# A change to a kernel

A Trainium2 kernel in raw Bass for eight cores. Each change is traced through the code before it is run; then its result is given, and at the end why.

## The inputs

From the reference program:

~~~python
D_MODEL = 1024
BATCH = 16
SEQ = 2048
DEPTH = 1
CHUNK = 64
MLSTM_HEADS = 4
MLSTM_HEAD_DIM = 256
MLSTM_DIM = MLSTM_HEADS * MLSTM_HEAD_DIM
FOX_HEADS = 16
FOX_HEAD_DIM = 64
FOX_DIM = FOX_HEADS * FOX_HEAD_DIM
Q_BLOCK = 128
FFN_DIM = 2816
CONV_WIDTH = 3
EPS = 1e-6
IN_SPLITS = (MLSTM_DIM, MLSTM_DIM, MLSTM_DIM, MLSTM_DIM, MLSTM_HEADS, MLSTM_HEADS,
             FOX_DIM, FOX_DIM, FOX_DIM, FOX_HEADS, D_MODEL, D_MODEL)
IN_COLS = sum(IN_SPLITS)
def setup_inputs(seed: int = 0) -> dict:
    key = jax.random.key(seed)
    ks = jax.random.split(key, 24)
    def nrm(k, shape, scale):
        return jax.random.normal(k, shape, jnp.float32) * scale
    L = DEPTH
    return {
        "x": nrm(ks[0], (BATCH, SEQ, D_MODEL), 1.0),
        "c": nrm(ks[1], (BATCH, D_MODEL), 1.0),
        "w_ada": nrm(ks[2], (L, D_MODEL, 6 * D_MODEL), 0.02),
        "b_ada": nrm(ks[3], (L, 6 * D_MODEL), 0.01),
        "norm1_w": 1.0 + nrm(ks[4], (L, D_MODEL), 0.02),
        "w_in": nrm(ks[5], (L, D_MODEL, IN_COLS), D_MODEL ** -0.5),
        "b_mlstm_i": nrm(ks[6], (L, MLSTM_HEADS), 0.1),
        "b_mlstm_f": jnp.linspace(3.0, 6.0, MLSTM_HEADS, dtype=jnp.float32) + nrm(ks[7], (L, MLSTM_HEADS), 0.1),
        "mlstm_norm_w": 1.0 + nrm(ks[8], (L, MLSTM_DIM), 0.02),
        "b_fox_f": jnp.linspace(1.0, 5.0, FOX_HEADS, dtype=jnp.float32) + nrm(ks[9], (L, FOX_HEADS), 0.1),
        "fox_q_norm_w": 1.0 + nrm(ks[10], (L, FOX_HEAD_DIM), 0.02),
        "fox_k_norm_w": 1.0 + nrm(ks[11], (L, FOX_HEAD_DIM), 0.02),
        "w_branch_mlstm": nrm(ks[12], (L, MLSTM_DIM, D_MODEL), MLSTM_DIM ** -0.5),
        "w_branch_fox": nrm(ks[13], (L, FOX_DIM, D_MODEL), FOX_DIM ** -0.5),
        "w_out": nrm(ks[14], (L, D_MODEL, D_MODEL), D_MODEL ** -0.5),
        "norm2_w": 1.0 + nrm(ks[15], (L, D_MODEL), 0.02),
        "w_up": nrm(ks[16], (L, D_MODEL, 2 * FFN_DIM), D_MODEL ** -0.5),
        "conv_w": nrm(ks[17], (L, CONV_WIDTH, 2 * FFN_DIM), CONV_WIDTH ** -0.5),
        "conv_b": nrm(ks[18], (L, 2 * FFN_DIM), 0.01),
        "w_down": nrm(ks[19], (L, FFN_DIM, D_MODEL), FFN_DIM ** -0.5),
    }
~~~

## The kernel

This version passes the check below. Parts that the changes do not touch are left out, as marked.

~~~python
import contextlib
import itertools
import numpy as np
import concourse.bass as bass
import concourse.mybir as mybir
from concourse.bass_utils import run_bass_kernel_spmd
F32 = mybir.dt.float32
BF16 = mybir.dt.bfloat16
AF = mybir.ActivationFunctionType
ALU = mybir.AluOpType
NCORES = 8
S = 2048
NB = 16
D = 1024
KC = 8
# ... lines 16 to 18 left out
O_MQ, O_MK, O_MV, O_MO, O_MI, O_MF = 0, 1024, 2048, 3072, 4096, 4100
O_FQ, O_FK, O_FV, O_FF, O_GA, O_GB = 4104, 5128, 6152, 7176, 7192, 8216
H_ = 4
B2, H4, P8, J16 = range(2), range(4), range(8), range(NB)
# ... lines 23 to 45 left out
        self.at = {k: i + 1 for i, k in enumerate(keys)}
# ... lines 47 to 49 left out
class Landed:
    def __init__(self, nc, st, name, per=1):
        self.h = st.enter_context(nc.semaphore(name))
        self.per = per
    def nth(self, n):
        return 16 * self.per * n
def prod(*a):
    return list(itertools.product(*a))
def build_program():
    nc = bass.Bass("TRN2", target_bir_lowering=False)
    def din(name, shape):
        return nc.dram_tensor(name, list(shape), F32, kind="ExternalInput").ap()
# ... lines 62 to 77 left out
    w_up = din("w_up", [D, 2 * FF])
    convT = din("convT", [128, 44, 3])
    convbT = din("convbT", [128, 44])
    w_down = din("w_down", [FF, D])
# ... lines 82 to 87 stand in the diff
    w_bf_v = w_bf.rearrange("(k p) n -> p k n", p=128)
    w_out_v = w_out.rearrange("(k p) n -> p k n", p=128)
    w_up_v = w_up.rearrange("(k p) n -> p k n", p=128)
    w_down_v = w_down.rearrange("(k p) n -> p k n", p=128)
    with contextlib.ExitStack() as st0:
        def SB(st, name, shape, dt):
            return st.enter_context(nc.sbuf_tensor(name, list(shape), dt))
        bkp = [st0.enter_context(nc.psum_tensor(f"bkp{i}", [128, 1024], F32)) for i in range(4)]
        bk = [bkp[i // 2][:, (i % 2) * 512:(i % 2 + 1) * 512] for i in range(8)]
        def bkb(i):
            return bk[i][:].bitcast(BF16)
        ident_bf = SB(st0, "ident_bf", [128, 128], BF16)
        ident_f = SB(st0, "ident_f", [128, 128], F32)
        maskb = SB(st0, "maskb", [128, 128], BF16)
        mask01 = SB(st0, "mask01", [128, 128], F32)
        bdones = SB(st0, "bdones", [128, 128], BF16)
        sel = SB(st0, "sel", [4, 512], F32)
        tmpc = SB(st0, "tmpc", [128, 512], F32)
        cT_sb = SB(st0, "cT_sb", [128, KC, 2], F32)
        sc = SB(st0, "sc", [128, KC, 2], BF16)
        badaT = SB(st0, "badaT", [128, 48], F32)
        n1w = SB(st0, "n1w", [128, KC], F32)
        n2w = SB(st0, "n2w", [128, KC], F32)
        mnw = SB(st0, "mnw", [128, KC], F32)
        bi = SB(st0, "bi", [4, 1], F32)
        nbf20 = SB(st0, "nbf20", [20, 1], F32)
        fqw_s = SB(st0, "fqw_s", [128, 1], F32)
        fkw_s = SB(st0, "fkw_s", [128, 1], F32)
        convw = SB(st0, "convw", [128, 44, 3], F32)
        convb = SB(st0, "convb", [128, 44], F32)
        adaT = SB(st0, "adaT", [128, 48, 2], F32)
# ... lines 119 to 126 stand in the diff
        with contextlib.ExitStack() as st:
            wk = SB(st, "wk", [128, KC, 256], BF16)
            wq = SB(st, "wq", [128, KC, 256], BF16)
            wv = SB(st, "wv", [128, KC, 256], BF16)
# ... lines 131 to 141 left out
        SB(st0, "hold", [128, 6144], BF16)
# ... lines 143 to 147 left out
        with contextlib.ExitStack() as st:
            xs[0] = [SB(st, f"xs0{i}", [128, D], F32) for i in range(3)]
            norm_bufs(st, "a", 0, NB)
            ones = [SB(st, f"ones{i}", [3, S], BF16) for i in range(2)]
        with contextlib.ExitStack() as st:
            ipre = SB(st, "ipre", [4, S], F32)
            spl = SB(st, "spl", [20, S], F32)
            negF = SB(st, "negF", [20, S], F32)
            Am = SB(st, "Am", [4, S], F32)
        st2 = contextlib.ExitStack()
        hmT = SB(st2, "hmT", [128, KC, S], BF16)
        with contextlib.ExitStack() as st:
            Grow = SB(st, "Grow", [4, S + 1], F32)
            A_tm = SB(st, "A_tm", [128, 64], F32)
            X_tm = SB(st, "X_tm", [128, 64], F32)
            GB = SB(st, "GB", [128, H_, 17], F32)
# ... lines 164 to 168 left out
            with contextlib.ExitStack() as stg:
                NP_ = SB(stg, "NP", [20, 3, S], BF16)
            qT1 = SB(st, "qT1", [128, 2, S], BF16)
            ktm1 = SB(st, "ktm1", [128, NB, 256], BF16)
            vA1 = SB(st, "vA1", [128, NB, 258], BF16)
            STb1 = SB(st, "STb1", [128, S], BF16)
# ... lines 175 to 180 left out
            DTa = SB(st, "DTa", [128, S], F32)
            Eba = SB(st, "Eba", [128, S], F32)
            ktm = [SB(st, "ktm0", [128, NB, 256], BF16), ktm1]
            vA = [SB(st, "vA0", [128, NB, 258], BF16), vA1]
# ... lines 185 to 190 stand in the diff
            qaug1 = [SB(st, f"qaug1{i}", [128, S], BF16) for i in range(2)]
            kaug1 = [SB(st, f"kaug1{i}", [128, S], BF16) for i in range(2)]
            vaug1 = SB(st, "vaug1", [128, NB, 3, 64], BF16)
            pT = [SB(st, f"pT{i}", [128, 1024], BF16) for i in range(3)]
# ... lines 195 to 198 left out
            qaug = [[SB(st, f"qaug0{i}", [128, S], BF16) for i in range(2)], qaug1]
            kaug = [[SB(st, f"kaug0{i}", [128, S], BF16) for i in range(2)], kaug1]
# ... lines 201 to 239 left out
        SS, MD, M2, VAR, FAC = range(5)
        w5src = {"bm": (w_bm_v, 0), "bf": (w_bf_v, 0), "ga": (w_in_v, O_GA), "gb": (w_in_v, O_GB)}
        def sig(name, keys):
            return Sig(nc, st0, name, keys)
# ... lines 244 to 250 stand in the diff
        l_ar = [landed(f"l_ar{i}") for i in range(4)]
        s_sc = sig("s_sc", ["sc"])
        s_ada = sig("s_ada", ["first"] + [*range(8)])
        s_adaT = sig("s_adaT", ["s0", "s1", "a0", "a1", "g0", "g1", "g2", "g3", "r0", "r1"])
        l_xs = {b: [landed(f"l_xs{b}{i}") for i in range(3)] for b in B2}
        l_xr = [landed(f"l_xr{i}") for i in range(2)]
        l_st1 = [landed(f"l_st1{i}") for i in range(3)]
# ... lines 258 to 263 left out
        s_evA = sig("s_evA", nkeys)
        s_evB = sig("s_evB", nkeys)
        s_pr2 = sig("s_pr2", prod(B2, J16))
        s_x1m = sig("s_x1m", prod(B2, J16))
# ... lines 268 to 278 stand in the diff
        l_mw = {n: landed(f"l_m{n}") for n in "qkv"}
# ... lines 280 to 286 stand in the diff
        s_mpj = sig("s_mpj", prod(B2, H4, range(24)))
        s_mev = sig("s_mev", prod(B2, H4, range(24)))
        s_kt = sig("s_kt", ht4)
        s_kte = sig("s_kte", ht4)
        s_sco = sig("s_sco", ht4)
        s_STb = sig("s_STb", ht4)
        s_qE = sig("s_qE", ht4)
        s_upd = sig("s_upd", prod(B2, H4, range(NB - 1), range(2)))
        s_C = sig("s_C", prod(B2, H4, range(1, NB), range(2)))
        s_Cb = sig("s_Cb", prod(B2, H4, range(1, NB)))
        s_o = sig("s_o", prod(B2, H4, J16))
        s_oS = sig("s_oS", prod(B2, H4, J16))
        s_ss = sig("s_ss", prod(B2, H4, J16))
        s_den = sig("s_den", prod(B2, H4, range(4), ("m1", "md", "m2", "var")))
        s_var = sig("s_var", prod(B2, H4, range(4), ("ln", "fac")))
        s_hm = sig("s_hm", ht4)
        s_ht = sig("s_ht", ht4)
        s_hte = sig("s_hte", ht4)
# ... lines 305 to 355 left out
        def pe_program(e):
            def group(out_ap, pairs, signal=None):
                n = len(pairs)
                for i, (l, r) in enumerate(pairs):
                    m = e.matmul(out_ap, lhsT=l, rhs=r, start=(i == 0), stop=(i == n - 1))
                if signal is not None:
                    m.then_inc(signal, 1)
                return m
            def transposes(b, t, j):
# ... lines 365 to 367 left out
                for hf, cs in ((0, range(NA[t])), (1, range(NA[t], KC))):
# ... lines 369 to 371 left out
                    for i, c in enumerate(cs):
                        m = e.transpose(out=bkb(tb[hf])[:, i * 128:(i + 1) * 128], in_=xb[:, c * 128:(c + 1) * 128], identity=ident_bf[:])
                    m.then_inc(s_tp.h, 1)
            def gate_rows(b, g):
# ... lines 376 to 391 stand in the diff
                m.then_inc(s_gtp.h, 1)
                e.wait_ge(s_gd.h, s_gd[b, "X"])
                for j in range(NB):
                    m = e.transpose(out=bk[1][:, j * 4:(j + 1) * 4], in_=Xm[0:4, j * 128:(j + 1) * 128], identity=ident_f[0:4, 0:4])
                m.then_inc(s_gtp.h, 1)
                for h in H4:
                    m = group(bk[2][:, h * 17:(h + 1) * 17], [(sel[0:4, h * 128:(h + 1) * 128], Grow[0:4, 0:S + 1:128])])
                m.then_inc(s_gtp.h, 1)
            def prep(b, n):
                sl = n % 2
                def proj(pj, w_, c, t):
                    if pj >= 2:
                        e.wait_ge(s_mev.h, s_mev[b, n, pj - 2])
                    elif n >= 1:
                        e.wait_ge(s_mev.h, s_mev[b, n - 1, 22 + pj])
                    for k in range(KC):
                        m = e.matmul(bk[6 + pj % 2], lhsT=w_[:, k, c * 128:(c + 1) * 128], rhs=hT[:, k, t * 512:(t + 1) * 512], start=(k == 0), stop=(k == KC - 1))
# ... lines 409 to 412 left out
                def proj_v(pj, j2):
                    e.wait_ge(s_mev.h, s_mev[b, n, pj - 2])
                    for jj in range(2):
                        j = j2 * 2 + jj
                        m = group(bk[6 + pj % 2][:, jj * 256:(jj + 1) * 256], [(hT[:, k, j * 128:(j + 1) * 128], wv[:, k, :]) for k in range(KC)])
# ... lines 418 to 420 left out
                    yield
                for t in range(4):
                    if t == 0:
                        e.wait_ge(l_mw["k"].h, l_mw["k"].nth(4 * b + n + 1))
# ... lines 425 to 435 stand in the diff
                    yield from proj(8 + 2 * t, wq, 0, t)
# ... lines 437 to 446 stand in the diff
                            m = e.transpose(out=bkb(4)[:, jj * 256 + c * 128:jj * 256 + (c + 1) * 128], in_=kT[:, c, j * 128:(j + 1) * 128], identity=ident_bf[:])
                    m.then_inc(s_kt.h, 1)
                    yield
# ... lines 450 to 453 left out
                    for jj in range(4):
                        js = slice((t * 4 + jj) * 128, (t * 4 + jj + 1) * 128)
                        m = group(bk[5][:, jj * 128:(jj + 1) * 128], [(kT[:, c, js], qT[sl][:, c, js]) for c in range(2)])
                    m.then_inc(s_sco.h, 1)
                    yield
                    if t == 0:
                        e.wait_ge(l_mw["v"].h, l_mw["v"].nth(4 * b + n + 1))
                    yield from proj_v(16 + 2 * t, 2 * t)
                    yield from proj_v(17 + 2 * t, 2 * t + 1)
            def heads(b, stream):
                def upd(h, j):
                    sl = h % 2
                    e.wait_ge(s_kte.h, s_kte[b, h, j // 4])
# ... lines 467 to 523 left out
            def fox(b):
                def scores(N):
# ... lines 526 to 528 left out
                    if n == n0:
                        e.wait_ge(s_fst.h, s_fst[b, p, 4 + g])
                        if g == 0:
                            e.wait_ge(l_aug[p % 2][hh].h, l_aug[p % 2][hh].nth(4 * b + p // 2 + 1))
                            e.wait_ge(l_augc[p % 2].h, l_augc[p % 2].nth(b + 1))
# ... lines 534 to 557 left out
                def project(N):
# ... lines 559 to 561 left out
                    if r < 6:
# ... lines 563 to 566 left out
                        if r == 0:
                            e.wait_ge(l_fw[l_][sl].h, l_fw[l_][sl].nth(nw))
# ... lines 569 to 585 left out
                    else:
                        if r == 6:
                            e.wait_ge(l_fw["v"][sl].h, l_fw["v"][sl].nth(nw))
# ... lines 589 to 598 left out
                for N in range(-40, 320):
# ... lines 600 to 607 left out
                    if b == 0 and N in ADA_N:
                        i = ADA_N.index(N)
                        e.wait_ge(l_ar[i].h, l_ar[i].nth(1))
# ... lines 611 to 617 left out
            def o_gate(b):
                for c in range(KC):
                    half, cl = c // 4, (c % 4) * 128
                    if b == 0 and c >= 4:
                        i = c - 4
                        e.wait_ge(l_ar[i].h, l_ar[i].nth(2))
# ... lines 624 to 626 left out
                    if c % 4 == 0:
                        e.wait_ge(l_wo[half].h, l_wo[half].nth(b + 1))
# ... lines 629 to 633 left out
            def branch(b):
                for c in range(KC):
                    c2, cl = c // 2, (c % 2) * 128
                    sl = c2 % 2
                    for t in range(4):
                        n5 = c * 4 + t
                        pb0 = (n5 % 2) * 4
                        ts_ = slice(t * 512, (t + 1) * 512)
                        for q, (nm, src) in enumerate((("bm", hmT), ("bf", hfT), ("ga", hT), ("gb", hT))):
                            if c % 2 == 0 and t == 0:
                                e.wait_ge(l_w5[nm][sl].h, l_w5[nm][sl].nth(2 * b + c2 // 2 + 1))
# ... lines 645 to 651 left out
            def out_proj(b):
# ... lines 653 to 659 left out
                e.wait_ge(l_wot.h, l_wot.nth(b + 1))
# ... lines 661 to 667 left out
            def mlp(b):
                gate_rows(b, 1)
                for half in range(2):
                    for f in range(NF):
                        u_ = half * (NF // 2) + f // 2
                        sl, fl = u_ % 2, (f % 2) * 128
                        if f % 2 == 0:
                            n = b * 11 + u_ // 2 + 1
                            e.wait_ge(l_wug[sl].h, l_wug[sl].nth(n))
                            e.wait_ge(l_wuv[sl].h, l_wuv[sl].nth(n))
# ... lines 678 to 689 left out
                    if half == 0:
                        e.wait_ge(l_wdn.h, l_wdn.nth(b + 1))
# ... lines 692 to 713 left out
            e.wait_ge(s_const.h, s_const["ones"])
            e.wait_ge(s_sc.h, 1)
            for i in range(4):
                e.wait_ge(l_wa[i].h, l_wa[i].nth(1))
# ... lines 718 to 738 left out
        def act_program(e):
            def stats(b, t, j, x_ap):
# ... lines 741 to 745 left out
                e.activation(out=stt[t, b][s2][:, 1:2], in_=stt[t, b][s2][:, 0:1], func=AF.Ln, bias=EPS, scale=1.0 / D).then_inc(s_nln.h, 1)
                e.wait_ge(s_nln.h, s_nln[b, t, j])
                e.activation(out=stt[t, b][s2][:, 2:3], in_=stt[t, b][s2][:, 1:2], func=AF.Exp, scale=-0.5).then_inc(s_nst.h, 1)
            def evac(b, t, j, aX, sh0):
                e.wait_ge(s_tp.h, s_tp[b, t, j, 0])
                tb = 4 + j % 2 if t == "a" else 6
                for c in range(NA[t]):
                    m = e.activation(out=hT[:, c, j * 128:(j + 1) * 128], in_=bkb(tb)[:, c * 128:(c + 1) * 128], func=AF.Identity,
                                     bias=adaT[:, sh0 + c, b:b + 1], scale=aX[:, c, b:b + 1])
# ... lines 755 to 766 stand in the diff
                e.activation(out=WA[:], in_=TW[:], func=AF.Exp).then_inc(s_stA.h, 1)
                e.wait_ge(s_gd.h, s_gd[b, "TD"])
                e.activation(out=DC[:], in_=TD[:], func=AF.Exp).then_inc(s_stA.h, 1)
                e.activation(out=EX[:], in_=X_tm[:].rearrange("p (j h) -> p h j", h=4), func=AF.Exp).then_inc(s_stA.h, 1)
            def prep(b, n):
                sl = n % 2
                def evac(pj, dst, scl):
                    yield
                    e.wait_ge(s_mpj.h, s_mpj[b, n, pj])
                    e.activation(out=dst, in_=bk[6 + pj % 2], func=AF.Identity, scale=scl).then_inc(s_mev.h, 1)
                    yield
                def evac_v(pj, j2):
                    yield
                    e.wait_ge(s_mpj.h, s_mpj[b, n, pj])
                    e.activation(out=vA[sl][:, j2 * 2:j2 * 2 + 2, 0:256], in_=bk[6 + pj % 2].rearrange("p (j c) -> p j c", c=256), func=AF.Identity).then_inc(s_mev.h, 1)
                    yield
                if n >= 1:
                    e.wait_ge(s_sco.h, s_sco[b, n - 1, 3])
                for t in range(4):
                    for c in range(2):
                        yield from evac(2 * t + c, kT[:, c, t * 512:(t + 1) * 512], 1.0)
# ... lines 788 to 804 stand in the diff
                        yield from evac(8 + 2 * t + c, qT[sl][:, c, t * 512:(t + 1) * 512], 1.0 / 16)
                if n == 0:
                    e.wait_ge(s_one.h, s_one[b])
                for t in range(4):
# ... lines 809 to 812 left out
            def heads(b, stream):
                def state(h, j):
# ... lines 815 to 817 left out
                    elif h >= 1:
                        e.wait_ge(s_o.h, s_o[b, h - 1, NB - 1])
                    e.activation(out=Cb[j % 2][:, :, 0:257], in_=Cf[j % 2][:], func=AF.Identity).then_inc(s_Cb.h, 1)
# ... lines 821 to 825 left out
                def factor(h, g):
# ... lines 827 to 829 left out
                    e.activation(out=sh[:, VAR, gs], in_=sh[:, VAR, gs], func=AF.Ln, scale=1.0 / 256).then_inc(s_var.h, 1)
                    e.wait_ge(s_var.h, s_var[b, h, g, "ln"])
                    e.activation(out=sh[:, FAC, gs], in_=sh[:, VAR, gs], func=AF.Exp, scale=-0.5).then_inc(s_var.h, 1)
# ... lines 833 to 849 left out
                e.wait_ge(l_np.h, l_np.nth(b + 1))
# ... lines 851 to 864 left out
            def fox(b):
                def soft(N):
# ... lines 867 to 870 left out
                    e.activation(out=pT[N % 3][:, 0:w], in_=bkp[N % 2][:, 0:w], func=AF.Exp).then_inc(s_fp.h, 1)
# ... lines 872 to 876 left out
                def root_ln(p, i):
# ... lines 878 to 880 left out
                    e.activation(out=rs[i % 2][:], in_=bk[6 + (3 * (i // 2) + i % 2) % 2], func=AF.Ln, bias=EPS, scale=1.0 / 64).then_inc(s_fln.h, 1)
                def root_exp(p, i):
                    e.wait_ge(s_fln.h, s_fln[b, p, i])
                    e.activation(out=rs[i % 2][:], in_=rs[i % 2][:], func=AF.Exp, scale=-0.5).then_inc(s_frs.h, 1)
# ... lines 885 to 912 left out
            def mlp(b):
                def first_tap(half, f, n, q, cbuf):
# ... lines 915 to 919 left out
                    e.activation(out=cbuf[f % 2][:], in_=bkp[2 * (f % 2) + q][:], func=AF.Identity, bias=convb[:, w_:w_ + 1], scale=convw[:, w_, 2:3]).then_inc(s_c.h, 1)
# ... lines 921 to 930 left out
                if b == 0:
                    for jj in range(9):
                        for j in (2 * jj, 2 * jj + 1):
                            if j < NB:
                                e.wait_ge(l_xs[1][j % 3].h, l_xs[1][j % 3].nth(j // 3 + 1))
# ... lines 936 to 938 left out
            e.wait_ge(l_small.h, l_small.nth(1))
            e.activation(out=sc[:], in_=cT_sb[:], func=AF.Silu).then_inc(s_sc.h, 1)
            for j in range(NB + 8):
                if j < NB:
                    e.wait_ge(l_xs[0][j % 3].h, l_xs[0][j % 3].nth(j // 3 + 1))
# ... lines 944 to 969 left out
        def dve_program(e):
# ... lines 971 to 977 left out
            def evac(b, t, j, aX, sh0):
                e.wait_ge(s_tp.h, s_tp[b, t, j, 1])
                tb = 6 + j % 2 if t == "a" else 7
                for i, c in enumerate(range(NA[t], KC)):
                    m = e.tensor_scalar(out=hT[:, c, j * 128:(j + 1) * 128], in0=bkb(tb)[:, i * 128:(i + 1) * 128],
                                        scalar1=aX[:, c, b:b + 1], scalar2=adaT[:, sh0 + c, b:b + 1], op0=ALU.mult, op1=ALU.add)
                m.then_inc(s_evB.h, 1)
            def gate_rows(b, g, gbc):
                for hf in range(2):
# ... lines 987 to 996 stand in the diff
                e.wait_ge(s_gd.h, s_gd[b, "G"])
                e.tensor_tensor(out=Xm[:], in0=negF[0:4, :], in1=Grow[:, 1:S + 1], op=ALU.subtract).then_inc(s_gd.h, 1)
                e.wait_ge(s_gtp.h, s_gtp[b, "A"])
                e.tensor_copy(out=A_tm[:], in_=bk[0][:, 0:64]).then_inc(s_gd.h, 1)
                e.wait_ge(s_gtp.h, s_gtp[b, "X"])
                e.tensor_scalar(out=X_tm[:], in0=bk[1][:, 0:64], scalar1=41.0, scalar2=None, op0=ALU.min).then_inc(s_gd.h, 1)
                e.wait_ge(s_gtp.h, s_gtp[b, "G"])
                e.tensor_copy(out=GB[:], in_=bk[2][:, 0:68].rearrange("p (h j) -> p h j", j=17)).then_inc(s_gd.h, 1)
                e.wait_ge(s_gd.h, s_gd[b, "GB"])
                e.tensor_tensor(out=TW[:], in0=A_tm[:].rearrange("p (j h) -> p h j", h=4), in1=GB[:, :, 1:17], op=ALU.subtract).then_inc(s_gd.h, 1)
                e.tensor_tensor(out=TD[:], in0=GB[:, :, 0:16], in1=GB[:, :, 1:17], op=ALU.subtract).then_inc(s_gd.h, 1)
                e.tensor_copy(out=NP_[:, 0, :], in_=negF[:]).then_inc(s_gd.h, 1)
                e.wait_ge(s_gd.h, s_gd[b, "n0"])
                e.tensor_tensor(out=spl[:], in0=negF[:], in1=NP_[:, 0, :], op=ALU.subtract).then_inc(s_gd.h, 1)
                e.wait_ge(s_gd.h, s_gd[b, "d0"])
                e.tensor_copy(out=NP_[:, 1, :], in_=spl[:]).then_inc(s_gd.h, 1)
                e.wait_ge(s_gd.h, s_gd[b, "n1"])
                e.tensor_tensor(out=spl[:], in0=spl[:], in1=NP_[:, 1, :], op=ALU.subtract).then_inc(s_gd.h, 1)
                e.wait_ge(s_gd.h, s_gd[b, "d1"])
                e.tensor_copy(out=NP_[:, 2, :], in_=spl[:]).then_inc(s_gd.h, 1)
            def prep(b, n):
# ... lines 1018 to 1024 left out
                for t in range(4):
                    ts_ = slice(t * 512, (t + 1) * 512)
# ... lines 1027 to 1030 left out
                    m.then_inc(s_kte.h, 1)
# ... lines 1032 to 1034 left out
                    e.tensor_tensor(out=STb[sl][:, ts_], in0=bk[5], in1=DTa[:, ts_], op=ALU.mult).then_inc(s_STb.h, 1)
                    yield
                    e.wait_ge(s_dtE.h, s_dtE[b, n, t])
# ... lines 1038 to 1042 left out
            def heads(b, stream):
                def carry(h, j):
                    for c in range(2):
# ... lines 1046 to 1053 left out
                        else:
                            e.wait_ge(s_C.h, s_C[b, h, j, c])
                            e.scalar_tensor_tensor(out=Cf[(j + 1) % 2][:, c, :], in0=Cf[j % 2][:, c, :], scalar=DC[:, h, j:j + 1], in1=bk[c][:, 0:257],
                                                   op0=ALU.mult, op1=ALU.add).then_inc(s_C.h, 1)
# ... lines 1058 to 1062 left out
                def variance(h, g):
# ... lines 1064 to 1074 left out
                    e.tensor_tensor(out=sh[:, VAR, gs], in0=sh[:, M2, gs], in1=sh[:, SS, gs], op=ALU.add).then_inc(s_den.h, 1)
# ... lines 1076 to 1084 left out
                e.wait_ge(l_np.h, l_np.nth(b + 1))
# ... lines 1086 to 1103 left out
            def fox(b):
# ... lines 1105 to 1146 left out
                for N in range(-40, 320 + 4):
# ... lines 1148 to 1150 left out
                    if b == 0 and N - 2 in ADA_N:
                        i = ADA_N.index(N - 2)
                        e.wait_ge(s_ada.h, s_ada[i])
                        if i == 0:
                            e.wait_ge(l_bg.h, l_bg.nth(1))
                        e.tensor_tensor(out=grow[:, i * 512:(i + 1) * 512], in0=bk[6 + i % 2][0:2, :], in1=grow[:, i * 512:(i + 1) * 512], op=ALU.add).then_inc(s_adaT.h, 1)
# ... lines 1157 to 1172 left out
            def o_gate(b):
# ... lines 1174 to 1179 left out
                if b == 0:
                    e.wait_ge(s_ada.h, s_ada[7])
                    psv = bk[4][:, 0:32].rearrange("p (c b) -> p c b", b=2)
                    for b_ in B2:
                        e.tensor_tensor(out=adaT[:, 24:40, b_], in0=psv[:, :, b_], in1=badaT[:, 24:40], op=ALU.add).then_inc(s_adaT.h, 1)
# ... lines 1185 to 1187 left out
            def branch(b):
                for c in range(KC):
                    for t in range(4):
# ... lines 1191 to 1197 left out
                        e.tensor_tensor(out=mgT[:, c, t * 512:(t + 1) * 512], in0=t1[i2][:], in1=t2[i2][:], op=ALU.add).then_inc(s_bt.h, 1)
            def residual(b, j):
# ... lines 1200 to 1202 left out
                if j >= 3:
                    e.wait_ge(l_st1[s3].h, l_st1[s3].nth((5 + (s3 == 0)) * b + (j - 3) // 3 + 1))
                e.tensor_tensor(out=x1[s3][:], in0=bkp[s3][:], in1=g1bc[:], op=ALU.mult).then_inc(s_x1m.h, 1)
                e.wait_ge(l_xr[sl].h, l_xr[sl].nth(n // 2 + 1))
                e.wait_ge(s_x1m.h, s_x1m[b, j])
                e.tensor_tensor(out=x1[s3][:], in0=x1[s3][:], in1=xr[sl][:], op=ALU.add).then_inc(s_x1.h, 1)
            def mlp(b):
# ... lines 1210 to 1217 left out
                def tap1(half, f, n, q, cbuf):
# ... lines 1219 to 1222 left out
                    e.scalar_tensor_tensor(out=c_[:, 1:1024], in0=ps[:, 0:1023], scalar=convw[:, w_, 1:2], in1=c_[:, 1:1024],
                                           op0=ALU.mult, op1=ALU.add).then_inc(s_t1.h, 1)
                    if half == 1:
                        e.tensor_tensor(out=c_[:, 0:1], in0=c_[:, 0:1], in1=hc[:, w_, 0:1], op=ALU.add)
                def tap0(half, f, n, q, cbuf):
# ... lines 1228 to 1231 left out
                    e.scalar_tensor_tensor(out=c_[:, 2:1024], in0=ps[:, 0:1022], scalar=convw[:, w_, 0:1], in1=c_[:, 2:1024],
                                           op0=ALU.mult, op1=ALU.add).then_inc(s_t0.h, 1)
                for half in range(2):
                    if half == 1:
# ... lines 1236 to 1239 left out
                        e.tensor_tensor(out=hc[:, :, 0], in0=hc[:, :, 0], in1=hx[:], op=ALU.add).then_inc(s_hc.h, 1)
# ... lines 1241 to 1248 left out
                    for jj in range(8):
# ... lines 1250 to 1255 left out
                        if n >= 2:
                            e.wait_ge(l_so[sl].h, l_so[sl].nth(n // 2))
                        e.tensor_tensor(out=ot[sl][:], in0=bkp[jj % (4 - 2 * half)][:], in1=g2bc[:], op=ALU.mult).then_inc(s_om.h, 1)
                        e.wait_ge(l_xq[sl].h, l_xq[sl].nth(n // 2 + 1))
                        e.wait_ge(s_om.h, s_om[b, j])
                        e.tensor_tensor(out=ot[sl][:], in0=ot[sl][:], in1=xq[sl][:], op=ALU.add).then_inc(s_ot.h, 1)
                if b == 0:
                    next_norm(8)
            e.wait_ge(l_small.h, l_small.nth(1))
# ... lines 1265 to 1270 left out
            for b in B2:
                e.tensor_tensor(out=adaT[:, 0:16, b], in0=psv[:, :, b], in1=badaT[:, 0:16], op=ALU.add).then_inc(s_adaT.h, 1)
            e.wait_ge(s_adaT.h, s_adaT["s1"])
            for b in B2:
                e.scalar_tensor_tensor(out=a1[:, :, b], in0=adaT[:, 8:16, b], scalar=1.0, in1=n1w[:], op0=ALU.add, op1=ALU.mult).then_inc(s_adaT.h, 1)
# ... lines 1276 to 1302 left out
                mlp(b)
                stage_end(e, stage_no(b, 7))
        def pool_program(e):
            def load(dst, src, sem):
# ... lines 1307 to 1312 stand in the diff
            e.wait_ge(s_const.h, s_const["ident_f"])
            e.tensor_copy(out=ident_bf[:], in_=ident_f[:]).then_inc(s_const.h, 1)
            e.affine_select(out=mask01[:], in_=tmpc[:, 0:128], pattern=[[1, 128]], compare_op=ALU.is_ge, fill=0.0, base=0, channel_multiplier=-1).then_inc(s_const.h, 1)
            e.wait_ge(s_const.h, s_const["mask01"])
            e.tensor_scalar(out=maskb[:], in0=mask01[:], scalar1=-1.0, scalar2=30000.0, op0=ALU.add, op1=ALU.mult).then_inc(s_const.h, 1)
            e.memset(bdones[:], 0.0).then_inc(s_const.h, 1)
            e.wait_ge(s_const.h, s_const["bd0"])
            e.memset(bdones[0:64, 0:64], 1.0).then_inc(s_const.h, 1)
            e.memset(bdones[64:128, 64:128], 1.0).then_inc(s_const.h, 1)
            e.affine_select(out=sel[:].rearrange("p (h j) -> p h j", j=128), in_=tmpc[0:4, :].rearrange("p (h j) -> p h j", j=128),
                            pattern=[[-1, 4], [0, 128]], compare_op=ALU.is_equal, fill=0.0, base=0, channel_multiplier=1).then_inc(s_const.h, 1)
            for i in range(2):
# ... lines 1325 to 1333 stand in the diff
            gate_and_head_weights(0)
            stage_end(e, stage_no(0, 1))
            for b in B2:
                for h in H4:
                    for t in range(4):
                        dv = DTa[:, t * 512:(t + 1) * 512].rearrange("p (j c) -> p j c", c=128)
                        e.wait_ge(s_dtD.h, s_dtD[b, h, t])
                        e.affine_select(out=dv, in_=dv, pattern=[[0, 4], [1, 128]], compare_op=ALU.is_ge, fill=0.0, base=0, channel_multiplier=-1).then_inc(s_dm.h, 1)
                    if h + 1 < 4:
                        for n, t_, o, last in (("k", wk, O_MK, 7), ("q", wq, O_MQ, 15), ("v", wv, O_MV, 23)):
                            e.wait_ge(s_mpj.h, s_mpj[b, h, last])
                            load(t_[:], w_in_v[:, :, o + 256 * (h + 1):o + 256 * (h + 1) + 256], l_mw[n])
# ... lines 1346 to 1414 left out
        def sp_program(e):
            for t_, src in ((cT_sb, cT), (badaT, b_adaT), (n1w, n1wT), (n2w, n2wT), (mnw, mnwT), (bi, b_i), (nbf20, b_f20), (fqw_s, fqw),
                            (fkw_s, fkw), (convw, convT), (convb, convbT)):
                e.dma_start(out=t_[:], in_=src).then_inc(l_small.h, 16)
            for j in range(NB):
# ... lines 1420 to 1422 left out
                if j == 2:
                    for r in range(2):
                        e.dma_start(out=grow[r:r + 1, 0:1024], in_=b_ada[2048:3072].rearrange("(o n) -> o n", o=1)).then_inc(l_bg.h, 16)
                        e.dma_start(out=grow[r:r + 1, 1024:2048], in_=b_ada[5120:6144].rearrange("(o n) -> o n", o=1)).then_inc(l_bg.h, 16)
                    e.wait_ge(s_const.h, s_const["ones"])
                    for i in range(2):
                        e.dma_start(out=one_d[i], in_=ones[i][:]).then_inc(l_one.h, 16)
# ... lines 1430 to 1435 stand in the diff
                def aug_rows(p):
                    s_ = p % 2
                    if p >= 2:
                        e.wait_ge(s_fs.h, s_fs[b, 40 * (p - 2) + 39])
                    for hh in range(2):
                        h = 2 * p + hh
                        if p < 2:
                            e.dma_start(out=qaug[s_][hh][64:67, :], in_=one_d[0]).then_inc(l_augc[s_].h, 16)
# ... lines 1444 to 1449 stand in the diff
                aug_rows(0)
                stage_end(e, stage_no(b, 2))
                for p in range(1, 8):
                    aug_rows(p)
# ... lines 1454 to 1464 left out
                for i in range(3):
                    e.wait_ge(l_st1[i].h, l_st1[i].nth((5 + (i == 0)) * (b + 1)))
# ... lines 1467 to 1484 left out
                for i in range(2):
                    e.wait_ge(l_so[i].h, l_so[i].nth(8 * (b + 1)))
# ... lines 1487 to 1539 left out
~~~

## The check

Each version is built for the chip and then run in the instruction-level simulator with its race detector on. The run must end, and the outputs must be finite and agree with the reference within bounds. A version can fail by a data race, a semaphore race, a deadlock, NaN or inf, wrong values, a read of memory that it has not written, or a refusal by the build. The simulator fills memory that was never written with NaN and refuses most reads of bytes that still belong to an earlier tile. The race detector takes semaphore waits and drains, with what follows from them, as order. Queue order serves between TensorE's matmuls and transposes, except in the row-tile case below; on another engine it does not order a compute instruction's write after an earlier compute instruction's read, whatever the distance. It also counts as data races, when nothing orders them, two engines on one PSUM bank and 32-partition quadrant, reads included; two matmuls from different row tiles of one tiling mode into one bank and quadrant; and two Pool instructions in which different Q7 cores both read or both write the same 16 partitions, the cores being counted from each operand's start partition. A wait on an engine's compute instruction covers its earlier compute instructions. Most reads of SBUF or PSUM bytes last written under another tensor's name are refused, padding included.

## Change 1, to the kernel above

~~~diff
--- before.py
+++ after.py
@@ -82,6 +82,7 @@
     out = nc.dram_tensor("out", [2, S, D], F32, kind="ExternalOutput").ap()
     np_d = nc.dram_tensor("np_d", [2, 20, 3, S], BF16).ap()
     one_d = nc.dram_tensor("one_d", [2, 3, S], BF16).ap()
+    g_d = nc.dram_tensor("g_d", [2, 4, S], F32).ap()
     w_in_v = w_in.rearrange("(k p) n -> p k n", p=128)
     w_ada_v = w_ada.rearrange("(k p) n -> p k n", p=128)
     w_bm_v = w_bm.rearrange("(k p) n -> p k n", p=128)
@@ -119,8 +120,7 @@
         a1 = SB(st0, "a1", [128, KC, 2], F32)
         a2 = SB(st0, "a2", [128, KC, 2], F32)
         grow = SB(st0, "grow", [2, 2048], F32)
-        wi = SB(st0, "wi", [128, KC, 4], BF16)
-        wf = SB(st0, "wf", [128, KC, 20], BF16)
+        wfi = SB(st0, "wfi", [128, KC, 36], BF16)
         with contextlib.ExitStack() as st:
             wa = [SB(st, f"wa{i}", [128, KC, 512], BF16) for i in range(4)]
         hT = SB(st0, "hT", [128, KC, S], BF16)
@@ -185,6 +185,7 @@
             STb = [SB(st, "STb0", [128, S], BF16), STb1]
             kT = SB(st, "kT", [128, 2, S], BF16)
             qT = [SB(st, "qT0", [128, 2, S], BF16), qT1]
+            Gb = [SB(st, f"Gb{i}", [128, 512], F32) for i in range(3)]
         Xm = ipre
         hfT = SB(st2, "hfT", [128, KC, S], BF16)
         with contextlib.ExitStack() as st:
@@ -244,7 +245,7 @@
         def landed(name, per=1):
             return Landed(nc, st0, name, per)
         s_stage = st0.enter_context(nc.semaphore("s_stage"))
-        s_const = sig("s_const", ["tmpc", "ident_f", "ident_bf", "mask01", "maskb", "bd0", "bd1", "bdones", "sel", "ones"])
+        s_const = sig("s_const", ["wfi", "tmpc", "ident_f", "ident_bf", "mask01", "maskb", "bd0", "bd1", "bdones", "sel", "ones"])
         l_small = landed("l_small", 11)
         l_bg = landed("l_bg", 4)
         l_wa = [landed(f"l_wa{i}") for i in range(4)]
@@ -268,11 +269,14 @@
         s_x1 = sig("s_x1", prod(B2, J16))
         s_gb = sig("s_gb", prod(B2, range(2), range(2)))
         s_gbc = sig("s_gbc", prod(B2, range(2), range(2)))
-        l_wi, l_wf = landed("l_wi"), landed("l_wf", 2)
+        l_wfi = landed("l_wfi", 3)
+        l_gd = landed("l_gd")
+        l_Gb = [landed(f"l_Gb{i}") for i in range(3)]
         l_one = landed("l_one", 2)
         l_np = landed("l_np")
-        s_gmm = sig("s_gmm", prod(B2, range(4), "if"))
-        s_gev = sig("s_gev", prod(B2, range(4), "if"))
+        s_gmm = sig("s_gmm", prod(B2, range(4)))
+        s_gev = sig("s_gev", prod(B2, range(4)))
+        s_gi = sig("s_gi", prod(B2, range(4)))
         s_spl = sig("s_spl", B2)
         s_gd = sig("s_gd", [(b, n) for b in B2 for n in ("F", "A", "G0", "G", "X", "At", "Xt", "GB", "TW", "TD", "n0", "d0", "n1", "d1", "n2")])
         s_gtp = sig("s_gtp", prod(B2, "AXG"))
@@ -280,7 +284,6 @@
         s_one = sig("s_one", B2)
         s_stA = sig("s_stA", prod(B2, "WDE"))
         ht4 = prod(B2, H4, range(4))
-        s_Gb = sig("s_Gb", ht4)
         s_dtD = sig("s_dtD", ht4)
         s_dtE = sig("s_dtE", ht4)
         s_dm = sig("s_dm", ht4)
@@ -376,16 +379,11 @@
                 for hf in range(2):
                     group(bk[6 + hf][:], [(sel[0:2, b * 128:(b + 1) * 128], grow[0:2, g * 1024 + hf * 512:g * 1024 + (hf + 1) * 512])], s_gb.h)
             def gates(b):
-                e.wait_ge(l_wi.h, l_wi.nth(b + 1))
-                e.wait_ge(l_wf.h, l_wf.nth(b + 1))
+                e.wait_ge(l_wfi.h, l_wfi.nth(b + 1))
                 for t in range(4):
-                    ts_ = slice(t * 512, (t + 1) * 512)
-                    if t >= 2:
-                        e.wait_ge(s_gev.h, s_gev[b, t - 2, "f"])
-                    group(bk[t % 2][0:4, :], [(wi[:, k, :], hT[:, k, ts_]) for k in range(KC)], s_gmm.h)
-                    group(bk[2 + t % 2][0:20, :], [(wf[:, k, :], hT[:, k, ts_]) for k in range(KC)], s_gmm.h)
+                    group(bk[t][0:36, :], [(wfi[:, k, :], hT[:, k, t * 512:(t + 1) * 512]) for k in range(KC)], s_gmm.h)
             def gate_columns(b):
-                e.wait_ge(s_gev.h, s_gev[b, 3, "f"])
+                e.wait_ge(s_gi.h, s_gi[b, 3])
                 e.wait_ge(s_gd.h, s_gd[b, "A"])
                 for j in range(NB):
                     m = e.transpose(out=bk[0][:, j * 4:(j + 1) * 4], in_=Am[0:4, j * 128:(j + 1) * 128], identity=ident_f[0:4, 0:4])
@@ -425,11 +423,6 @@
                     yield from proj(2 * t, wk, 0, t)
                     yield from proj(2 * t + 1, wk, 1, t)
                 for t in range(4):
-                    if t >= 1:
-                        e.wait_ge(s_dtE.h, s_dtE[b, n, t - 1])
-                    elif n >= 1:
-                        e.wait_ge(s_kte.h, s_kte[b, n - 1, 3])
-                    group(bk[4], [(sel[0:4, n * 128:(n + 1) * 128], Grow[0:4, 1 + t * 512:1 + (t + 1) * 512])], s_Gb.h)
                     yield
                     if t == 0:
                         e.wait_ge(l_mw["q"].h, l_mw["q"].nth(4 * b + n + 1))
@@ -437,10 +430,10 @@
                     yield from proj(9 + 2 * t, wq, 1, t)
                 e.wait_ge(s_mev.h, s_mev[b, n, 15])
                 for t in range(4):
-                    if t == 0:
-                        e.wait_ge(s_dtE.h, s_dtE[b, n, 3])
-                    else:
+                    if t >= 1:
                         e.wait_ge(s_kte.h, s_kte[b, n, t - 1])
+                    elif n >= 1:
+                        e.wait_ge(s_kte.h, s_kte[b, n - 1, 3])
                     for jj in range(4):
                         j = t * 4 + jj
                         for c in range(2):
@@ -755,12 +748,9 @@
                 m.then_inc(s_evA.h, 1)
             def gates(b):
                 for t in range(4):
-                    ts_ = slice(t * 512, (t + 1) * 512)
-                    e.wait_ge(s_gmm.h, s_gmm[b, t, "i"])
-                    e.activation(out=ipre[:, ts_], in_=bk[t % 2][0:4, :], func=AF.Identity, bias=bi[:, 0:1]).then_inc(s_gev.h, 1)
-                    e.wait_ge(s_gmm.h, s_gmm[b, t, "f"])
-                    e.activation(out=spl[:, ts_], in_=bk[2 + t % 2][0:20, :], func=AF.Exp, bias=nbf20[:, 0:1], scale=-1.0).then_inc(s_gev.h, 1)
-                e.wait_ge(s_gev.h, s_gev[b, 3, "f"])
+                    e.wait_ge(s_gmm.h, s_gmm[b, t])
+                    e.activation(out=spl[:, t * 512:(t + 1) * 512], in_=bk[t][0:20, :], func=AF.Exp, bias=nbf20[:, 0:1], scale=-1.0).then_inc(s_gev.h, 1)
+                e.wait_ge(s_gev.h, s_gev[b, 3])
                 e.activation(out=spl[:], in_=spl[:], func=AF.Ln, bias=1.0).then_inc(s_spl.h, 1)
             def gate_factors(b):
                 e.wait_ge(s_gd.h, s_gd[b, "TW"])
@@ -788,17 +778,18 @@
                 if n >= 2:
                     e.wait_ge(s_o.h, s_o[b, n - 2, NB - 1])
                 for t in range(4):
-                    e.wait_ge(s_Gb.h, s_Gb[b, n, t])
+                    i_ = 16 * b + 4 * n + t
+                    e.wait_ge(l_Gb[i_ % 3].h, l_Gb[i_ % 3].nth(i_ // 3 + 1))
                     if n >= 1:
                         e.wait_ge(s_STb.h, s_STb[b, n - 1, t])
                         e.wait_ge(s_qE.h, s_qE[b, n - 1, t])
                     for jj in range(4):
                         j = 4 * t + jj
-                        m = e.activation(out=DTa[:, j * 128:(j + 1) * 128], in_=bk[4][:, jj * 128:(jj + 1) * 128], func=AF.Exp, bias=A_tm[:, j * 4 + n:j * 4 + n + 1], scale=-1.0)
+                        m = e.activation(out=DTa[:, j * 128:(j + 1) * 128], in_=Gb[i_ % 3][:, jj * 128:(jj + 1) * 128], func=AF.Exp, bias=A_tm[:, j * 4 + n:j * 4 + n + 1], scale=-1.0)
                     m.then_inc(s_dtD.h, 1)
                     for jj in range(4):
                         j = 4 * t + jj
-                        m = e.activation(out=Eba[:, j * 128:(j + 1) * 128], in_=bk[4][:, jj * 128:(jj + 1) * 128], func=AF.Exp, bias=GB[:, n, j:j + 1], scale=-1.0)
+                        m = e.activation(out=Eba[:, j * 128:(j + 1) * 128], in_=Gb[i_ % 3][:, jj * 128:(jj + 1) * 128], func=AF.Exp, bias=GB[:, n, j:j + 1], scale=-1.0)
                     m.then_inc(s_dtE.h, 1)
                     yield
                     for c in range(2):
@@ -987,10 +978,14 @@
                     e.wait_ge(s_gb.h, s_gb[b, g, hf])
                     e.tensor_copy(out=gbc[:, hf * 512:(hf + 1) * 512], in_=bk[6 + hf][:]).then_inc(s_gbc.h, 1)
             def gates(b):
+                for t in range(4):
+                    e.wait_ge(s_gev.h, s_gev[b, t])
+                    e.tensor_copy(out=ipre[:, t * 512:(t + 1) * 512], in_=bk[t][32:36, :]).then_inc(s_gi.h, 1)
                 e.wait_ge(s_spl.h, s_spl[b])
                 e.tensor_tensor_scan(out=negF[:], data0=spl[:], data1=spl[:], initial=0.0, op0=ALU.add, op1=ALU.max).then_inc(s_gd.h, 1)
                 e.wait_ge(s_gd.h, s_gd[b, "F"])
-                e.tensor_tensor(out=Am[:], in0=ipre[:], in1=negF[0:4, :], op=ALU.add).then_inc(s_gd.h, 1)
+                e.wait_ge(s_gi.h, s_gi[b, 3])
+                e.scalar_tensor_tensor(out=Am[:], in0=ipre[:], scalar=bi[:, 0:1], in1=negF[0:4, :], op0=ALU.add, op1=ALU.add).then_inc(s_gd.h, 1)
                 e.memset(Grow[:, 0:1], 0.0).then_inc(s_gd.h, 1)
                 e.wait_ge(s_gd.h, s_gd[b, "A"])
                 e.tensor_tensor_scan(out=Grow[:, 1:S + 1], data0=Am[:], data1=Am[:], initial=0.0, op0=ALU.max, op1=ALU.max).then_inc(s_gd.h, 1)
@@ -1307,6 +1302,8 @@
                 e.dma_start(out=dst, in_=src).then_inc(sem.h, 16)
             for i in range(4):
                 load(wa[i][:], w_ada_v[:, :, i * 512:(i + 1) * 512], l_wa[i])
+            e.memset(wfi[:], 0.0).then_inc(s_const.h, 1)
+            e.wait_ge(s_const.h, s_const["wfi"])
             e.memset(tmpc[:], 1.0).then_inc(s_const.h, 1)
             e.wait_ge(s_const.h, s_const["tmpc"])
             e.affine_select(out=ident_f[:], in_=tmpc[:, 0:128], pattern=[[-1, 128]], compare_op=ALU.is_equal, fill=0.0, base=0, channel_multiplier=1).then_inc(s_const.h, 1)
@@ -1325,9 +1322,9 @@
                 m = e.memset(ones[i][:], (1.0, -1.0)[i])
             m.then_inc(s_const.h, 1)
             def gate_and_head_weights(b):
-                load(wi[:], w_in_v[:, :, O_MI:O_MI + 4], l_wi)
-                load(wf[:, :, 0:4], w_in_v[:, :, O_MF:O_MF + 4], l_wf)
-                load(wf[:, :, 4:20], w_in_v[:, :, O_FF:O_FF + 16], l_wf)
+                load(wfi[:, :, 32:36], w_in_v[:, :, O_MI:O_MI + 4], l_wfi)
+                load(wfi[:, :, 0:4], w_in_v[:, :, O_MF:O_MF + 4], l_wfi)
+                load(wfi[:, :, 4:20], w_in_v[:, :, O_FF:O_FF + 16], l_wfi)
                 for n, t_, o in (("k", wk, O_MK), ("q", wq, O_MQ), ("v", wv, O_MV)):
                     load(t_[:], w_in_v[:, :, o:o + 256], l_mw[n])
             e.wait_ge(s_xn.h, s_xn[0, "a", 9])
@@ -1430,6 +1427,17 @@
             e.wait_ge(l_one.h, l_one.nth(1))
             stage_end(e, stage_no(0, 1))
             for b in B2:
+                e.wait_ge(s_gd.h, s_gd[b, "G"])
+                e.dma_start(out=g_d[b], in_=Grow[:, 1:S + 1]).then_inc(l_gd.h, 16)
+                e.wait_ge(l_gd.h, l_gd.nth(b + 1))
+                def gate_row(h, t):
+                    i = 16 * b + 4 * h + t
+                    if 4 * h + t >= 3:
+                        h3, t3 = divmod(4 * h + t - 3, 4)
+                        e.wait_ge(s_dtE.h, s_dtE[b, h3, t3])
+                    e.dma_start(out=Gb[i % 3][:], in_=g_d[b, h:h + 1, t * 512:(t + 1) * 512].to_broadcast([128, 512])).then_inc(l_Gb[i % 3].h, 16)
+                for t in range(3):
+                    gate_row(0, t)
                 e.wait_ge(s_gd.h, s_gd[b, "n2"])
                 e.dma_start(out=np_d[b], in_=NP_[:]).then_inc(l_np.h, 16)
                 e.wait_ge(l_np.h, l_np.nth(b + 1))
@@ -1444,6 +1452,8 @@
                             e.dma_start(out=kaug[s_][hh][67:70, :], in_=one_d[1]).then_inc(l_augc[s_].h, 16)
                         e.dma_start(out=kaug[s_][hh][64:67, :], in_=np_d[b, 4 + h]).then_inc(l_aug[s_][hh].h, 16)
                         e.dma_start(out=qaug[s_][hh][67:70, :], in_=np_d[b, 4 + h]).then_inc(l_aug[s_][hh].h, 16)
+                for h, t in prod(H4, range(4))[3:]:
+                    gate_row(h, t)
                 e.wait_ge(s_qE.h, s_qE[b, 3, 3])
                 e.wait_ge(s_mev.h, s_mev[b, 3, 23])
                 e.wait_ge(s_oS.h, s_oS[b, 2, NB - 1])
~~~

### Trace

1. Hunks, in order.
 - `g_d`: DRAM [2,4,2048] F32.
 - `wi`, `wf` become `wfi` [128,8,36] BF16: f gates in columns 0:20, i gates in 32:36.
 - `Gb`: three [128,512] F32 tiles, last in the heads stack.
 - `s_const` gains "wfi" first.
 - `l_wfi` (per 3), `l_gd`, `l_Gb[3]` and `s_gi` are new; `s_gmm` and `s_gev` drop to 4 keys per b; `l_wi`, `l_wf` and `s_Gb` go.
 - PE `gates`: one M=36 group per t into `bk[t]`; `gate_columns` waits `s_gi`.
 - PE `prep`: the Gb matmul into `bk[4]` and its waits go; the `s_kt` waits change.
 - Per t, ACT `gates` only does the f exp; ACT `prep` reads `Gb[i_ % 3]`.
 - DVE `gates` copies `bk[t][32:36]` to `ipre`, and the bias `bi` moves into the Am op.
 - Pool: memset of `wfi`, three loads.
 - SP: store of `Grow` to `g_d`, then 16 broadcast loads per b.

2. Who writes all of `wfi`? `e.memset(wfi[:], 0.0)` covers all 36 columns, then `e.wait_ge(s_const.h, s_const["wfi"])` stands on Pool ahead of the loads. Columns 20:32 stay zero. The three loads give 48, and `l_wfi.nth(1)` is 16·3·1 = 48; b=1 needs 96. The loads cast F32 to BF16 from GpSimd, where the Trainium skill's DMA page allows a cast. The guard before `gate_and_head_weights(1)` is in left-out lines.

3. Does the renumbered `s_const` agree? Pool increments for wfi first and tmpc second; the keys list wfi, tmpc, ident_f in that order. Every wait goes through the key, so "tmpc" now means 2 and is met by the second increment.

4. PE `gates`: t=0..3 writes `bk[0]`..`bk[3]`, partitions 0:36, 512 fp32, one bank each. No bank repeats within a b, so the dropped t-2 wait is not missed. Banks 0 to 3 are the ones the old code also used first here. Each t opens its own group with `start`, on quadrants 0 and 1 of its own bank.

5. Do ACT and DVE meet on a bank? ACT reads `bk[t][0:20]`, quadrant 0; DVE reads `bk[t][32:36]`, quadrant 1, and only after `e.wait_ge(s_gev.h, s_gev[b, t])`. That wait also carries the matmul's completion, since ACT had waited `s_gmm[b, t]`. The Trainium skill's PSUM page puts collisions at bank × quadrant, and here both quadrant and time differ. DVE reads PSUM as F32 from partition 32, a quadrant start, and writes SBUF partitions 0:4.

6. Can the transposes of `gate_columns` overwrite bank 0 early? PE waits `s_gi[b, 3]`, after all four DVE copies, each behind the matching ACT read. Banks 0, 1 and 2 are free of both readers.

7. Values: formerly `ipre` = i + `bi`, then `Am = ipre + negF`. Now `ipre` = i raw and Am is `(ipre + bi) + negF`. All operands start at partition 0; `bi` is [4,1], a legal pointer scalar. `ipre` is next touched as `Xm`, which is written whole without reading it. No other printed reader sees the missing bias.

8. Same-engine order on DVE: `e.wait_ge(s_gi.h, s_gi[b, 3])` stands before the Am op, so the copies have landed. `Xm` overwrites `ipre` only after `s_gd[b, "G"]`, which follows "A". The `s_gd` sequence F, A, G0, G keeps its order.

9. `Grow` to `g_d`: SP waits `s_gd[b, "G"]`, stores [4,2048] from `Grow[:, 1:S + 1]`, then waits `l_gd.nth(b + 1)` = 16, then 32, before any row load. So the DRAM read after write is ordered by a full completion count. Each b has its own half of `g_d`. The broadcast source repeats an address, which the DMA page permits for sources.

10. Slots: i = 16b+4h+t. First trips i=0,1,2: slots 0,1,2, no wait, each count 16. i=3 (h=0, t=3): slot 0, waits `s_dtE[b,0,0]`, the last ACT read of i=0; ACT then waits nth(2) = 32. Middle i=9 (h=2, t=1): waits `s_dtE` for 6 = (1,2), slot 0, nth 4. Last for b=0, i=15: slot 0, waits (3,0), nth 6. b=1 opens with i=16,17,18 on slots 1,2,0, whose last readers were i=13,14,15 in b=0; `s_gd[1,"G"]` comes after those. nth for 16 is 6, and slot 1 had i=1,4,7,10,13 (five): agrees. One transfer is in flight per slot, so no mixed count arises.

11. Does `s_dtE` cover both reads of a tile? The DTa activations precede the Eba ones on ACT, and the increment is on the last Eba one; a wait on it covers the earlier ones. Every byte of a tile is written by its DMA under the name `Gb` before ACT reads.

12. Waits lost with the Gb matmul: `s_dtE[b,n,t-1]`, `s_kte[b,n-1,3]`, `s_dtE[b,n,3]`, and ACT's `s_Gb`. `bk[4]` now holds only the kT transposes: n≥1, t=0 waits `s_kte[b, n - 1, 3]`, later t wait the previous `s_kte`. For n=0 its last users lie in an earlier stage. ACT's DTa and Eba overwrites remain behind `s_STb` and `s_qE`; `A_tm` and `GB` reads follow the earlier `s_gd[b, "TD"]` wait. Does anything else lean on ACT knowing PE here? qT is behind `s_o[b, n - 2, NB - 1]` and then `s_mpj`, kT behind `s_sco`. None does.

13. Is there a cycle through SP? The first three loads need only "G". Then come "n2" and the `np_d` store that `heads` awaits through `l_np`, with no `s_dtE` before them. Row i needs dtE of i-3, which needs row i-3. The thirteen remaining loads precede `s_qE[b,3,3]`, which needs them anyway. PE has lost waits only, and its `yield` count stays.

14. Space: `wfi` adds 192 bytes, `Gb` 6,144 per partition. Printed heads-stage items come to roughly 190 KiB with `Gb`; lines 164 to 168 and 175 to 180 are left out, so the total cannot be formed. `Gb` comes last in its stack, so no other heads buffer moves relative to the fox ones. `aug_rows(0)` follows `s_qE[b,3,3]`, after the last `Gb` read. Whether an unseen prefetch lands on the `Gb` bytes is in left-out lines.

15. Weighing: no printed line shows a fault. The riskiest new access is the DMA refill of `Gb[i % 3]` under ACT's reads, closed by `e.wait_ge(s_dtE.h, s_dtE[b, h3, t3])`; next is DVE's read of `bk[t][32:36]`, closed by the `s_gev` wait. What remains is space and unseen prefetch into the bytes past `qT0`. The forecast is that the version passes.

Verdict before the run: it passes the check (chance of passing: 80 in 100).

### Result

The version passed the check. It also gave the right result on a Trainium2 chip.

## Why change 1 passed

A near version failed with a data race:

~~~text
RaceCondition: Serialization hazard (Pool instruction with Q7 core 0 writing SBUF partitions 64-79 then Pool instruction with Q7 core 4 writing SBUF partitions 64-79): the earlier instruction is Pool instruction #16 and engine Pool is only synchronized with Pool instructions through #14 when the current instruction issues; two Q7 cores both reading, or both writing, the same 16 SBUF partitions at the same time can corrupt data and hang the Pool engine (seen on trn2 hardware). Make the Pool engine wait for the earlier instruction's completion before it issues the current one.
Earlier instruction:
[cut]
~~~

From that version to this one:

~~~diff
--- before.py
+++ after.py
@@ -246,5 +246,5 @@
             return Landed(nc, st0, name, per)
         s_stage = st0.enter_context(nc.semaphore("s_stage"))
-        s_const = sig("s_const", ["tmpc", "ident_f", "ident_bf", "mask01", "maskb", "bd0", "bd1", "bdones", "sel", "wfi", "ones"])
+        s_const = sig("s_const", ["wfi", "tmpc", "ident_f", "ident_bf", "mask01", "maskb", "bd0", "bd1", "bdones", "sel", "ones"])
         l_small = landed("l_small", 11)
         l_bg = landed("l_bg", 4)
@@ -1303,4 +1303,6 @@
             for i in range(4):
                 load(wa[i][:], w_ada_v[:, :, i * 512:(i + 1) * 512], l_wa[i])
+            e.memset(wfi[:], 0.0).then_inc(s_const.h, 1)
+            e.wait_ge(s_const.h, s_const["wfi"])
             e.memset(tmpc[:], 1.0).then_inc(s_const.h, 1)
             e.wait_ge(s_const.h, s_const["tmpc"])
@@ -1317,5 +1319,4 @@
             e.affine_select(out=sel[:].rearrange("p (h j) -> p h j", j=128), in_=tmpc[0:4, :].rearrange("p (h j) -> p h j", j=128),
                             pattern=[[-1, 4], [0, 128]], compare_op=ALU.is_equal, fill=0.0, base=0, channel_multiplier=1).then_inc(s_const.h, 1)
-            e.memset(wfi[:], 0.0).then_inc(s_const.h, 1)
             for i in range(2):
                 m = e.memset(ones[i][:], (1.0, -1.0)[i])
@@ -1327,5 +1328,4 @@
                 for n, t_, o in (("k", wk, O_MK), ("q", wq, O_MQ), ("v", wv, O_MV)):
                     load(t_[:], w_in_v[:, :, o:o + 256], l_mw[n])
-            e.wait_ge(s_const.h, s_const["wfi"])
             e.wait_ge(s_xn.h, s_xn[0, "a", 9])
             gate_and_head_weights(0)
~~~

The easiest place to break was where the `wfi` memset stands among the Pool instructions. It spans 128 partitions from start 0, so core 4 writes partitions 64-79. `e.memset(bdones[64:128, 64:128], 1.0)` starts at 64, so there core 0 writes 64-79. The rule, from the check and the message, is that two Q7 cores may not both write the same 16 partitions without a wait on completion or an explicit drain between them.

In the near version the `wfi` memset follows the `sel` `affine_select`, with no Pool wait between it and the two `bdones` block memsets. The message as printed does not name the lines, but the Pool code leaves one reading, since only one earlier write starts at partition 64 and only the `wfi` memset and its wait differ: #16 is the `bdones[64:128, 64:128]` memset, #14 the full `bdones` memset that the "bd0" wait covers, and the later instruction the `wfi` memset.

This version puts `e.memset(wfi[:], 0.0)` ahead of `tmpc` and follows it at once with `e.wait_ge(s_const.h, s_const["wfi"])`, so it has completed before the start-64 memset issues. The remaining constant writes after that memset, `sel` on 4 partitions and `ones` on 3, involve only core 0 on its first partitions, so no second core meets 64-79.

The other new paths hold too: within a b, `s_dtE[b, h3, t3]` guards each refill of `Gb`, and `s_gev[b, t]` keeps DVE behind ACT on each gate bank.

The trace in hindsight. The forecast was right. Steps 4 to 6 and 9 to 13 carry it for the banks, the DRAM round trip and the slots. Recounted: 48 and 96 for `l_wfi`, 13 remaining rows, 192 and 6,144 bytes all agree. No step's conclusion is false, but step 13's "PE has lost waits only" holds for `prep` alone: in `gate_columns` PE now waits `s_gi[b, 3]`, which DVE posts, and this closes no cycle because those copies need only `s_gev`.

A gap remains: step 2 used the "wfi" wait only to order the memset before the loads, and step 3 checked only the key order. Neither compared the memset's cores with those of `bdones[64:128, 64:128]`, the hazard the near version met. Step 15 therefore ranked other accesses as riskiest.

Steps 2 and 14 left open the guard before the second weight load, the space total and an unseen prefetch, all in left-out lines; the pass settles these for the simulator, and the chip run gave the right result.

To carry over. When adding a Pool memset that covers 128 partitions, check its Pool neighbours for operands that start at another partition, such as 64, and find the completion wait or explicit drain between them.
